# A change to a kernel

A Trainium2 kernel in Tile. Each change is traced through the code before it is run; then its result is given, and at the end why.

## The inputs

From the reference program:

~~~python
D_MODEL = 1024
BATCH = 1
SEQ = 1024
DEPTH = 1
CHUNK = 64
MIX_W = D_MODEL
FOX_W = MIX_W // 2
LRU_W = MIX_W - FOX_W
FOX_HEADS = 8
FOX_HD = FOX_W // FOX_HEADS
LRU_BLOCKS = 8
LRU_BW = LRU_W // LRU_BLOCKS
LRU_C = 8.0
CONV_K = 4
D_FF = 4 * D_MODEL
Q_BLOCK = 128
LN_EPS = 1e-5
DN_ALPHA = (2.0 * DEPTH) ** 0.25
DN_BETA = (8.0 * DEPTH) ** -0.25
Q_OFF = 0
K_OFF = Q_OFF + FOX_W
V_OFF = K_OFF + FOX_W
LX_OFF = V_OFF + FOX_W
LG_OFF = LX_OFF + LRU_W
FG_OFF = LG_OFF + LRU_W
IN_COLS = FG_OFF + FOX_HEADS
kernel_name = "fox_rglru_macaron_deepnorm_block"
_drawn_inputs = setup_inputs
def setup_inputs(seed: int = 0) -> dict:
    key = jax.random.key(seed)
    ks = iter(jax.random.split(key, 32))
    f32 = jnp.float32
    def nrm(shape, scale):
        return jax.random.normal(next(ks), shape, f32) * scale
    d_in, d_ff = D_MODEL ** -0.5, D_FF ** -0.5
    x = jax.random.normal(next(ks), (BATCH, SEQ, D_MODEL), f32)
    w_in = nrm((DEPTH, D_MODEL, IN_COLS), d_in)
    w_in = w_in.at[:, :, V_OFF:V_OFF + FOX_W].multiply(DN_BETA)
    a0 = jax.random.uniform(next(ks), (DEPTH, LRU_W), f32, 0.9, 0.999)
    p = a0 ** (1.0 / LRU_C)
    lru_lambda = jnp.log(p) - jnp.log1p(-p)
    return {
        "x": x,
        "ffn1_w_gate": nrm((DEPTH, D_MODEL, D_FF), d_in),
        "ffn1_w_up": nrm((DEPTH, D_MODEL, D_FF), d_in),
        "ffn1_w_down": nrm((DEPTH, D_FF, D_MODEL), d_ff * DN_BETA),
        "ln1_g": 1.0 + nrm((DEPTH, D_MODEL), 0.02),
        "ln1_b": nrm((DEPTH, D_MODEL), 0.02),
        "w_in": w_in,
        "b_forget": 3.0 + nrm((DEPTH, FOX_HEADS), 0.1),
        "conv_w": nrm((DEPTH, CONV_K, LRU_W), CONV_K ** -0.5),
        "conv_b": nrm((DEPTH, LRU_W), 0.02),
        "rg_wa": nrm((DEPTH, LRU_BLOCKS, LRU_BW, LRU_BW), LRU_BW ** -0.5),
        "rg_ba": nrm((DEPTH, LRU_BLOCKS, LRU_BW), 0.02),
        "rg_wx": nrm((DEPTH, LRU_BLOCKS, LRU_BW, LRU_BW), LRU_BW ** -0.5),
        "rg_bx": nrm((DEPTH, LRU_BLOCKS, LRU_BW), 0.02),
        "lru_lambda": lru_lambda,
        "w_out": nrm((DEPTH, MIX_W, D_MODEL), (MIX_W ** -0.5) * DN_BETA),
        "ln2_g": 1.0 + nrm((DEPTH, D_MODEL), 0.02),
        "ln2_b": nrm((DEPTH, D_MODEL), 0.02),
        "ffn2_w_gate": nrm((DEPTH, D_MODEL, D_FF), d_in),
        "ffn2_w_up": nrm((DEPTH, D_MODEL, D_FF), d_in),
        "ffn2_w_down": nrm((DEPTH, D_FF, D_MODEL), d_ff * DN_BETA),
        "ln3_g": 1.0 + nrm((DEPTH, D_MODEL), 0.02),
        "ln3_b": nrm((DEPTH, D_MODEL), 0.02),
    }
def setup_inputs(seed=0):
    import zlib
    import numpy as np
    out = dict(_drawn_inputs(seed))
    spreads = {}
    factors = {'ln1_g': 2.671,
     'b_forget': 64.0,
     'rg_ba': 30.05,
     'rg_bx': 28.697,
     'ln2_g': 2.831,
     'ln2_b': 2.847,
     'ln3_g': 7.538,
     'ln3_b': 7.769}
    for name, (base, spread) in spreads.items():
        noise = np.random.default_rng([zlib.crc32(name.encode()), seed]).standard_normal(out[name].shape)
        drawn = base * np.exp(spread * noise) if base else spread * noise
        out[name] = __import__('jax').numpy.asarray(drawn.astype(out[name].dtype))
    for name, factor in factors.items():
        out[name] = (out[name] * factor).astype(out[name].dtype)
    return out
~~~

## The kernel

This version passes the check below.

~~~python
import math
from contextlib import ExitStack, contextmanager
import concourse.bass as bass
import concourse.tile as tile
from concourse import mybir
from concourse._compat import with_exitstack
from concourse.masks import make_identity
F32 = mybir.dt.float32
F32R = mybir.dt.float32r
I32 = mybir.dt.int32
AF = mybir.ActivationFunctionType
ALU = mybir.AluOpType
PSUM = bass.MemoryType.PSUM
DRAM = bass.MemoryType.DRAM
P = 128
D = 1024
T = 1024
FF = 4096
KT = D // P
NT = T // P
H = 512
FOX = 512
HEADS = 8
Q_OFF, K_OFF, V_OFF, LX_OFF, LG_OFF, FG_OFF = 0, 512, 1024, 1536, 2048, 2560
ALPHA = 2.0 ** 0.25
EPS = 1e-5
VW = 256 + 2 * HEADS
PRODUCTS = {
    1: (4, ("11", "22", ALU.add), ((0, 0, 1), (1, 1, 1))),
    2: (5, ("11", None, None), ((1, 0, 1), (1, 1, -1))),
    3: (0, ("12", "22", ALU.subtract), ((0, 1, 1), (1, 1, 1))),
    4: (3, ("21", "11", ALU.subtract), ((0, 0, 1), (1, 0, 1))),
    5: (6, ("22", None, None), ((0, 0, -1), (0, 1, 1))),
    6: (1, ("11", "12", ALU.add), ((1, 1, 1),)),
    7: (2, ("21", "22", ALU.add), ((0, 0, 1),)),
}
GELU_C = math.sqrt(2.0 / math.pi)
def f32(ap):
    return ap.bitcast(F32)
class Block:
    def __init__(self, ctx, tc):
        self.tc, self.nc, self.ctx = tc, tc.nc, ctx
        self.n = 0
        self.A, self.xT = {}, {}
        def pool(name, bufs=1, **kw):
            return ctx.enter_context(tc.tile_pool(name=name, bufs=bufs, **kw))
        self.const = pool("const")
        self.rawp = pool("rawp", 2)
        self.rowp = pool("rowp", NT)
        self.small = pool("small", 4)
        self.dram = pool("scr", 1, space=DRAM)
        nc = self.nc
        self.ident = self.const.tile([P, P], F32, name="ident")
        make_identity(nc, self.ident)
        self.eps = self.const.tile([P, 1], F32, name="eps")
        nc.vector.memset(self.eps, EPS)
    @contextmanager
    def pool(self, name, bufs=1, **kw):
        with self.tc.tile_pool(name=self.nm(name), bufs=bufs, reuse_waits="tile", **kw) as p:
            yield p
    @contextmanager
    def banks(self):
        with self.pool("bank", 8, space=PSUM) as ps:
            yield lambda: ps.tile([P, H], F32, tag="b", name=self.nm("b"))
    def fetch(self, dst, src):
        if self.fetched is None:
            self.fetched = self.nc.sync.dma_start(dst, src)
        else:
            with self.tc.issue_after(self.fetched.ins):
                self.fetched = self.nc.sync.dma_start(dst, src)
    def row(self):
        return self.rowp.tile([P, D], F32, tag="row", name=self.nm("row"))
    def rows(self):
        r = {i: self.row() for i in (4, 5, 6, 7, 0, 1, 2, 3)}
        return [r[i] for i in range(NT)]
    def open_acc(self, src, half):
        if half == 0:
            self.acc = self.rows()
        for i in range(4 * half, 4 * half + 4):
            self.fetch(self.acc[i], src[i * P:(i + 1) * P, :])
            self.scale_acc(i)
    def scale_acc(self, i):
        self.nc.gpsimd.tensor_scalar(self.acc[i], self.acc[i], ALPHA, 1.0, op0=ALU.mult, op1=ALU.mult)
    @contextmanager
    def psum(self):
        with self.pool("psS", 2, space=PSUM) as self.psS, self.pool("psA", 4, space=PSUM) as self.psA:
            yield
    def nm(self, s):
        self.n += 1
        return f"{s}_{self.n}"
    def s_tile(self):
        return self.psS.tile([P, 2, H], F32, tag="s", name=self.nm("s"))
    def s_banks(self):
        s = self.s_tile()
        return iter([s[:, 0, :], s[:, 1, :]]).__next__
    def a_tile(self):
        return self.psA.tile([P, H], F32, tag="a", name=self.nm("a"))
    def raw(self, shape):
        return self.rawp.tile(shape, F32, tag="raw", name=self.nm("raw"))
    def split(self, src, shape, pool, tag):
        nc = self.nc
        hi = pool.tile(shape, F32R, tag=tag, name=self.nm("hi"))
        lo = pool.tile(shape, F32R, tag=tag, name=self.nm("lo"))
        nc.scalar.copy(hi, src)
        nc.vector.tensor_tensor(lo, src, f32(hi), ALU.subtract)
        return hi, lo
    def split_ws(self, src, k):
        hi, lo = (self.wsp.tile([P, 4 * VW], F32R, tag="ws", name=self.nm("w"))[:, 0:D].rearrange("p (k c) -> p k c", k=k) for _ in range(2))
        self.nc.scalar.copy(hi, src)
        self.nc.vector.tensor_tensor(lo, src, f32(hi), ALU.subtract)
        return hi, lo
    def mm3(self, out, lhs, rhs, first, last):
        mm = self.nc.tensor.matmul
        (ah, al), (bh, bl) = lhs, rhs
        mm(out, ah, bh, start=first, stop=False)
        mm(out, ah, bl, start=False, stop=False)
        mm(out, al, bh, start=False, stop=last)
    def open_xT(self, pool, half):
        self.xT[half] = [[pool.tile([P, 4, H], F32R, tag=f"w{2 * n + l}", name=self.nm("xT")) for l in range(2)] for n in range(2)]
    def x_parts(self, half, k):
        return tuple(t[:, k % 4, :] for t in self.xT[half][k // 4])
    def to_xT(self, i, in_s):
        nc = self.nc
        cols = slice((i % 4) * P, (i % 4 + 1) * P)
        bank = self.s_banks() if in_s else self.a_tile
        for half in range(2):
            xh, xl = (t[:, :, cols] for t in self.xT[i // 4][half])
            pt = self.transposed(self.acc[i], half, bank)
            nc.scalar.copy(xh, pt)
            self.mark = nc.vector.tensor_tensor(xl, pt, f32(xh), ALU.subtract)
        self.scale_acc(i)
    def load_gb(self, g, b, gb):
        for t, v in zip(gb, (g, b)):
            self.fetch(t, bass.AP(tensor=v.tensor, offset=v.offset, ap=[[0, P], [1, D]]))
        self.nc.gpsimd.tensor_scalar(gb[0], gb[0], -1.0, 1.0, op0=ALU.mult, op1=ALU.mult)
        self.gb = gb
    def layer_norm(self, i, last=NT - 1):
        nc, v, gb = self.nc, self.nc.vector, self.gb
        a = self.acc[i]
        st = self.small.tile([P, 2, 6], F32, tag="st", name=self.nm("st"))
        for j in range(2):
            v.bn_stats(st[:, j, :], a[:, j * H:(j + 1) * H])
        s = self.small.tile([P, 8], F32, tag="ln", name=self.nm("ln"))
        mv, sd, y, w = s[:, 0:2], s[:, 2:3], s[:, 3:4], s[:, 4:5]
        v.bn_aggr(mv, st)
        v.scalar_tensor_tensor(a, a, mv[:, 0:1], gb[0], op0=ALU.subtract, op1=ALU.mult)
        nc.scalar.activation(sd, mv[:, 1:2], AF.Sqrt, bias=self.eps)
        v.tensor_scalar(w, mv[:, 1:2], EPS, 0.5, op0=ALU.add, op1=ALU.mult)
        v.reciprocal(y, sd)
        v.scalar_tensor_tensor(w, y, w, y, op0=ALU.mult, op1=ALU.mult)
        v.scalar_tensor_tensor(y, w, 1.5, y, op0=ALU.subtract, op1=ALU.mult)
        if i != last:
            nc.scalar.activation(a, a, AF.Copy, scale=y)
            nc.gpsimd.tensor_tensor(a, a, gb[1], ALU.add)
        else:
            v.scalar_tensor_tensor(a, a, y, gb[1], op0=ALU.mult, op1=ALU.add)
    def project(self, out, w, half, wsl=slice(0, P)):
        for k in range(KT):
            self.mm3(out, (w[0][:, k, wsl], w[1][:, k, wsl]), self.x_parts(half, k), k == 0, k == KT - 1)
    def down_tile(self, i, f_tiles, scale, halves=(0, 1)):
        ts = slice(i * P, (i + 1) * P)
        for d in halves:
            ds = slice(d * H, (d + 1) * H)
            pa = self.a_tile()
            for n, (h, w) in enumerate(f_tiles):
                self.mm3(pa, tuple(v[:, ts] for v in h), tuple(v[:, ds] for v in w), n == 0, n == len(f_tiles) - 1)
            self.nc.vector.scalar_tensor_tensor(self.acc[i][:, ds], pa, scale, self.acc[i][:, ds], op0=ALU.mult, op1=ALU.add)
    def open_blocks(self, pool, names):
        for n in names:
            t = tuple(pool.tile([P, KT if n == "1" else 4, H], F32R, name=self.nm("A" + n)) for _ in range(2))
            if n == "1":
                self.A["11"] = tuple(v[:, 0:4, :] for v in t)
                self.A["12"] = tuple(v[:, 4:KT, :] for v in t)
            else:
                self.A[n] = t
    def transposed(self, rows, half, bank):
        pt = bank()
        for k in range(4):
            c = (4 * half + k) * P
            self.nc.tensor.transpose(pt[:, k * P:(k + 1) * P], rows[:, c:c + P], self.ident)
        return pt.rearrange("p (k t) -> p k t", t=P)
    def block_parts(self, name, j, src, eng=None):
        hi, lo = (t[:, :, j * P:(j + 1) * P] for t in self.A[name])
        self.nc.scalar.copy(hi, src)
        (eng or self.nc.vector).tensor_tensor(lo, src, f32(hi), ALU.subtract)
    def blocks_1(self, j, rows, bank):
        for half, name in enumerate(("11", "12")):
            self.block_parts(name, j, self.transposed(rows, half, bank))
    def blocks_2(self, rows, bank, tmp):
        nc, v = self.nc, self.nc.vector
        r1, r2 = rows[0:4], rows[4:NT]
        t21, s = [], []
        for j in range(4):
            t21.append(tmp())
            s.append(tmp())
            nc.scalar.copy(t21[j], self.transposed(r2[j], 0, bank))
            a22 = self.transposed(r2[j], 1, bank)
            v.tensor_tensor(s[j], a22, t21[j], ALU.add)
            self.block_parts("s1", j, s[j])
            self.block_parts("22", j, a22)
        yield
        for j in range(4):
            a11, a12 = (self.transposed(r1[j], half, bank) for half in range(2))
            v.tensor_tensor(s[j], s[j], a11, ALU.subtract)
            self.block_parts("s2", j, s[j])
            v.tensor_tensor(t21[j], a11, t21[j], ALU.subtract)
            self.block_parts("s3", j, t21[j], nc.gpsimd)
            v.tensor_tensor(s[j], a12, s[j], ALU.subtract)
            self.block_parts("s4", j, s[j], nc.gpsimd)
            yield
    def gate_up(self, wg, wu, h_d, rows, bank, tp, wsp, aside=None):
        nc, v = self.nc, self.nc.vector
        A = self.A
        views = [w.rearrange("(k p) f -> p k f", p=P) for w in (wg, wu)]
        def block(dt=F32):
            return wsp.tile([P, 4, P], dt, tag="ws", name=self.nm("ws"))
        def weights(pair, n, w):
            r = self.raw([P, KT, 2 * P])
            nc.sync.dma_start(r, views[n][:, :, pair * 2 * P:(pair + 1) * 2 * P])
            b11, b12 = r[:, 0:4, 0:P], r[:, 0:4, P:]
            b21, b22 = r[:, 4:KT, 0:P], r[:, 4:KT, P:]
            def parts(src):
                hi, lo = block(F32R), block(F32R)
                nc.scalar.copy(hi, src)
                v.tensor_tensor(lo, src, f32(hi), ALU.subtract)
                return hi, lo
            def less(x, y):
                t = tp.tile([P, 4, P], F32, tag="t", name=self.nm("t"))
                v.tensor_tensor(t, x, y, ALU.subtract)
                return t
            w["11"] = parts(b11)
            if pair == 0:
                w["21"] = parts(b21)
            yield
            t1 = less(b12, b11)
            w["t1"] = parts(t1)
            if pair == 0:
                t2 = less(b22, t1)
                w["t4"] = parts(less(b21, t2))
                yield
                w["t2"] = parts(t2)
            else:
                t2 = less(b22, t1)
                w["t2"] = parts(t2)
            yield
            w["22"] = parts(b22)
            yield
            w["t3"] = parts(less(b22, b12))
            yield
            if pair:
                w["21"] = parts(b21)
                w["t4"] = parts(less(b21, t2))
        def halves(n):
            t = [self.row() for _ in range((n + 1) // 2)]
            return [t[k // 2][:, k % 2 * H:(k % 2 + 1) * H] for k in range(n)]
        class Matrix:
            def __init__(m):
                m.w = {}
                m.p1, m.p5 = halves(2)
            def product(m, n, a):
                x = bank()
                for k in range(4):
                    self.mm3(x, tuple(t[:, k, :] for t in m.w[n]), tuple(t[:, k, :] for t in A[a]), k == 0, k == 3)
                return x
            def one(m):
                nc.scalar.copy(m.p1, m.product("11", "11"))
            def two(m):
                v.tensor_tensor(m.c[0], m.product("21", "12"), m.p1, ALU.add)
            def five(m):
                nc.scalar.copy(m.p5, m.product("t1", "s1"))
            def six(m):
                v.tensor_tensor(m.u, m.product("t2", "s2"), m.p1, ALU.add)
                v.tensor_tensor(m.c[1], m.u, m.p5, ALU.add)
            def three(m):
                v.tensor_tensor(m.c[1], m.product("22", "s4"), m.c[1], ALU.add)
            def seven(m):
                v.tensor_tensor(m.u, m.product("t3", "s3"), m.u, ALU.add)
                v.tensor_tensor(m.c[3], m.u, m.p5, ALU.add)
            def four(m):
                v.tensor_tensor(m.c[2], m.product("t4", "22"), m.u, ALU.add)
            def four_alone(m):
                nc.scalar.copy(m.c[2], m.product("t4", "22"))
            def seven_four(m):
                m.seven()
                v.tensor_tensor(m.c[2], m.c[2], m.u, ALU.add)
        def silu(g):
            for t in g:
                nc.scalar.activation(t, t, AF.Silu)
        for pair in range(FF // P // 2):
            if pair == 0:
                gate, up = Matrix(), Matrix()
                g0, h0, g1, h1, u = (self.row() for _ in range(5))
                us, s5 = (u[:, 0:H], u[:, H:]), g0[:, 0:H]
            else:
                gate = Matrix()
                g0, g1, ug, h0, h1 = (self.row() for _ in range(5))
                up = Matrix()
                u = self.row()
                us, s5 = (ug[:, 0:H], u[:, 0:H]), ug[:, H:]
            h = h0, h1
            gate.u, up.u = us
            gate.c = [g[:, k * H:(k + 1) * H] for g in (g0, g1) for k in range(2)]
            up.c = [h[n][:, m * H:(m + 1) * H] for m in range(2) for n in range(2)]
            w = [weights(pair, n, m.w) for n, m in enumerate((gate, up))]
            if pair == 0:
                blocks = self.blocks_2(rows, bank, block)
                for x in w:
                    next(x)
                gate.one()
                next(blocks)
                gate.two()
                up.one()
                for x in w:
                    next(x)
                up.two()
                for step in ("five", "four_alone", "six", "three", "seven_four"):
                    for m in (gate, up):
                        getattr(m, step)()
                        next(blocks, None)
                    for x in w:
                        next(x, None)
                silu(gate.c)
            else:
                for x in w:
                    list(x)
                for m in (gate, up):
                    for step in ("one", "two", "five", "six", "three", "seven", "four"):
                        getattr(m, step)()
                    if m is gate:
                        silu(gate.c)
            def finish(pair=pair, gate=gate, up=up, h=h, u=u, s5=s5):
                for x, y in zip(up.c, gate.c):
                    v.tensor_tensor(x, x, y, ALU.mult)
                a11, a12, a21, a22 = up.c
                v.tensor_tensor(s5, a11, a12, ALU.add)
                v.tensor_tensor(u[:, 0:H], a11, a22, ALU.add)
                v.tensor_tensor(u[:, H:], a21, a22, ALU.add)
                v.tensor_tensor(a21, a21, a11, ALU.subtract)
                v.tensor_tensor(a12, a12, a22, ALU.subtract)
                d = h_d[pair // 4][:, pair % 4].rearrange("r p t -> p r t")
                for n, t in enumerate((*h, u)):
                    nc.gpsimd.dma_start(d[:, 2 * n:2 * n + 2], t.rearrange("p (r t) -> p r t", r=2))
                return nc.gpsimd.dma_start(d[:, 6], s5)
            if pair == FF // P // 2 - 1:
                return finish
            store = finish()
            if aside is not None and pair == 2:
                with self.tc.issue_after(store.ins):
                    aside()
    def down_ffn(self, wd, h_d, ln, order, vp, wp, finish, src, hooks, tail, after=None):
        nc, v = self.nc, self.nc.vector
        NQ, last = FF // P // 8, len(order) - 1
        wd_v = wd.rearrange("(q two p) d -> two p q d", two=2, p=P)
        with self.pool("dn_gb") as gp, self.pool("dn_b") as bp, self.pool("dn_t", 3) as tp:
            homes = {"11": bp, "22": vp, "21": wp, "12": wp}
            blocks, raws, banks = {}, {}, {}
            self.fetched = None
            def load(slot):
                if slot >= NQ * len(order):
                    return
                n, q = divmod(slot, NQ)
                idx, (b, c, _), _ = PRODUCTS[order[n]]
                raws[slot] = self.raw([P, 4, H])
                self.fetch(raws[slot], h_d[q][idx].rearrange("f p t -> p f t"))
                for name in (b, c):
                    if name and (name, q) not in blocks:
                        t = blocks[name, q] = homes[name].tile([P, 4, H], F32, tag=f"w{q}", name=self.nm("wd"))
                        j = int(name[1]) - 1
                        self.fetch(t, wd_v[int(name[0]) - 1][:, 4 * q:4 * q + 4, j * H:(j + 1) * H])
            def parts(src):
                t = self.wsp.tile([P, 4 * VW], F32R, tag="ws", name=self.nm("ws"))
                hi, lo = t[:, 0:H], t[:, H:2 * H]
                nc.scalar.copy(hi, src)
                self.mark = v.tensor_tensor(lo, src, f32(hi), ALU.subtract)
                return hi, lo
            def operands(n, f):
                q, j = divmod(f, 4)
                b, c, op = PRODUCTS[order[n]][1]
                x = parts(raws[NQ * n + q][:, j, :])
                y = blocks[b, q][:, j, :]
                if c:
                    t = tp.tile([P, H], F32, tag="t", name=self.nm("t"))
                    (nc.gpsimd if n == last else v).tensor_tensor(t, y, blocks[c, q][:, j, :], op)
                    y = t
                return x, parts(y)
            def product(n, f, t, x, y):
                self.mm3(banks[n][t], tuple(p[:, t * P:(t + 1) * P] for p in x), y, f == 0, f == 4 * NQ - 1)
            def add(n, t, m, j, sign):
                a = self.acc[4 * m + t][:, j * H:(j + 1) * H]
                v.scalar_tensor_tensor(a, banks[n][t], 0.5 * sign, a, op0=ALU.mult, op1=ALU.add)
            def adds(n, t):
                return [lambda c=c: add(n, t, *c) for c in PRODUCTS[order[n]][2]]
            def norm(i):
                self.layer_norm(i)
            def rest():
                with self.tc.issue_after(self.mark.ins):
                    finish()
            def open_gb():
                self.load_gb(*ln, [gp.tile([P, D], F32, name=self.nm("gb")) for _ in range(2)])
            tasks = {(0, 3): [rest], (0, 12): [lambda: self.open_acc(src, 0)], (3, 8): [open_gb]}
            tasks[1, 8] = [lambda: self.open_acc(src, 1)]
            for n in range(last):
                for t in range(4):
                    tasks[n + 1, 2 + t] = adds(n, t)
            for (n, f), g in hooks(norm).items():
                tasks.setdefault((n, f), []).extend(g)
            for slot in range(2):
                load(slot)
            for n in range(len(order)):
                if n % 2 == 0:
                    banks[n] = [self.a_tile() for _ in range(4)]
                else:
                    s = [self.s_tile() for _ in range(2)]
                    banks[n] = [s[t // 2][:, t % 2, :] for t in range(4)]
                held = []
                for f in range(4 * NQ):
                    held.append((f, *operands(n, f)))
                    if n < last or f < 4 * NQ - tail:
                        for t in range(4):
                            product(n, f, t, *held[-1][1:])
                        held = []
                    for g in tasks.get((n, f), []):
                        g()
                    if f % 4 == 3:
                        load(NQ * n + f // 4 + 2)
            for t in range(4):
                for f, x, y in held:
                    product(last, f, t, x, y)
                for g in adds(last, t):
                    g()
                norm(4 + t)
                if after:
                    after(4 + t)
    def log1p_exp_neg_abs(self, pool, x, shape):
        nc = self.nc
        e, z, z2, s = (pool.tile(shape, F32, name=self.nm("lp")) for _ in range(4))
        nc.scalar.activation(e, x, AF.Abs)
        nc.scalar.activation(e, e, AF.Exp, scale=-1.0)
        nc.vector.tensor_scalar(z, e, 2.0, None, op0=ALU.add)
        nc.vector.reciprocal(z, z)
        nc.vector.tensor_tensor(z, z, e, ALU.mult)
        nc.vector.tensor_tensor(z2, z, z, ALU.mult)
        nc.vector.tensor_scalar(s, z2, 1.0 / 17, None, op0=ALU.mult)
        for k in range(7, 0, -1):
            nc.vector.scalar_tensor_tensor(s, s, 1.0 / (2 * k + 1), z2, op0=ALU.add, op1=ALU.mult)
        nc.vector.scalar_tensor_tensor(s, s, 1.0, z, op0=ALU.add, op1=ALU.mult)
        nc.vector.tensor_scalar(s, s, 2.0, None, op0=ALU.mult)
        return s
    def mixer_consts(self, conv_w, conv_b, wa, ba, wx, bx, lam, b_forget, w_in):
        nc, c = self.nc, self.const
        self.cw = c.tile([P, 4, 4], F32, name="cw")
        for k in range(4):
            nc.gpsimd.dma_start(self.cw[:, :, k], conv_w[k].rearrange("(c p) -> p c", p=P))
        vecs = []
        for nme, v in (("cb", conv_b), ("hba", ba.rearrange("b j -> (b j)")), ("hbx", bx.rearrange("b j -> (b j)")), ("lam", lam)):
            t = c.tile([P, 4], F32, name=nme)
            nc.gpsimd.dma_start(t, v.rearrange("(c p) -> p c", p=P))
            vecs.append(t)
        self.cb, self.hba, self.hbx, lam_t = vecs
        for t in (self.hba, self.hbx):
            nc.vector.tensor_scalar(t, t, 0.5, None, op0=ALU.mult)
        self.sp2 = c.tile([P, 4], F32, name="sp2")
        self.spm4 = c.tile([P, 4], F32, name="spm4")
        l1p = self.log1p_exp_neg_abs(c, lam_t, [P, 4])
        nc.vector.tensor_scalar(lam_t, lam_t, -1.0, 0.0, op0=ALU.mult, op1=ALU.max)
        nc.vector.tensor_tensor(l1p, l1p, lam_t, ALU.add)
        nc.vector.tensor_scalar(self.sp2, l1p, 2.0, None, op0=ALU.mult)
        nc.vector.tensor_scalar(self.spm4, l1p, -4.0, None, op0=ALU.mult)
        self.gate_src = [w.rearrange("(c two) i j -> two c i j", two=2) for w in (wa, wx)]
        self.gate_raw = c.tile([P, 2, P], F32, name="gate_raw")
        nc.gpsimd.memset(self.gate_raw, 0.0)
        self.bf = c.tile([P, HEADS], F32, name="bf")
        nc.gpsimd.dma_start(self.bf, bass.AP(tensor=b_forget.tensor, offset=b_forget.offset, ap=[[0, P], [1, HEADS]]))
        wr = c.tile([P, KT, HEADS], F32, name="wfr")
        nc.gpsimd.dma_start(wr, w_in.rearrange("(k p) f -> p k f", p=P)[:, :, FG_OFF:FG_OFF + HEADS])
        self.fgz = c.tile([P, HEADS, NT], F32, name="fgz")
        self.wf = wr
        self.tri = c.tile([P, P], F32, name="tri")
        self.ones = c.tile([P, P], F32, name="ones")
        nc.gpsimd.memset(self.ones, 1.0)
        nc.gpsimd.affine_select(self.tri, self.ones, pattern=[[1, P]], compare_op=ALU.is_ge, fill=0.0, base=0, channel_multiplier=-1)
    def gate_w(self, c, tp):
        raw = self.gate_raw
        for n, src in enumerate(self.gate_src):
            for b in range(2):
                self.nc.gpsimd.dma_start(raw[b * 64:(b + 1) * 64, n, b * 64:(b + 1) * 64], src[b, c])
        return self.split(raw, [P, 2, P], tp, "gw")
    def lru(self, c, half, s, tp, mix, state, between):
        nc, v = self.nc, self.nc.vector
        def tmp(tag, shape=(P, H), dt=F32):
            return tp.tile(list(shape), dt, tag=tag, name=self.nm(tag))
        zx = tp.tile([P, H + 3], F32, tag="zx", name=self.nm("zx"))
        if half == 0:
            v.memset(zx[:, 0:3], 0.0)
        else:
            v.tensor_copy(zx[:, 0:3], state["z"])
        nc.scalar.copy(zx[:, 3:], s[:, 0, :])
        if half == 0:
            state["z"] = self.small.tile([P, 3], F32, tag="zc", name=self.nm("zc"))
            v.tensor_copy(state["z"], zx[:, H:H + 3])
        g = tmp("g")
        nc.scalar.activation(g, s[:, 1, :], AF.Square)
        nc.gpsimd.tensor_scalar(g, g, 0.044715, 1.0, op0=ALU.mult, op1=ALU.add)
        v.tensor_tensor(g, g, s[:, 1, :], ALU.mult)
        nc.scalar.activation(g, g, AF.Tanh, scale=GELU_C)
        v.scalar_tensor_tensor(g, g, 1.0, s[:, 1, :], op0=ALU.add, op1=ALU.mult)
        u = tmp("u")
        v.tensor_scalar(u, zx[:, 3:], self.cw[:, c, 3:4], self.cb[:, c:c + 1], op0=ALU.mult, op1=ALU.add)
        for k in (2, 1, 0):
            v.scalar_tensor_tensor(u, zx[:, k:k + H], self.cw[:, c, k:k + 1], u, op0=ALU.mult, op1=ALU.add)
        uh, ul = tmp("ua", dt=F32R), tmp("ue", dt=F32R)
        nc.scalar.copy(uh, u)
        v.tensor_tensor(ul, u, f32(uh), ALU.subtract)
        between()
        gates = []
        for n in range(2):
            pa = self.a_tile()
            self.mm3(pa, tuple(w[:, n, :] for w in state["w"]), (uh, ul), True, True)
            gates.append(pa)
        t, tg, a, e = tmp("t"), tmp("tg"), tmp("ua"), tmp("ue")
        nc.scalar.activation(t, gates[0], AF.Tanh, bias=self.hba[:, c:c + 1], scale=0.5)
        nc.scalar.activation(tg, gates[1], AF.Tanh, bias=self.hbx[:, c:c + 1], scale=0.5)
        nc.scalar.activation(a, t, AF.Exp, bias=self.spm4[:, c:c + 1], scale=self.spm4[:, c:c + 1])
        nc.scalar.activation(t, t, AF.Tanh, bias=self.sp2[:, c:c + 1], scale=self.sp2[:, c:c + 1])
        v.tensor_scalar(a, a, 0.5, 0.5, op0=ALU.mult, op1=ALU.add)
        v.scalar_tensor_tensor(e, t, 1.0, a, op0=ALU.add, op1=ALU.mult)
        v.scalar_tensor_tensor(e, e, 2.0, a, op0=ALU.subtract, op1=ALU.mult)
        v.scalar_tensor_tensor(a, t, 1.0, e, op0=ALU.subtract, op1=ALU.mult)
        v.scalar_tensor_tensor(tg, tg, 1.0, u, op0=ALU.add, op1=ALU.mult)
        v.tensor_tensor(tg, tg, e, ALU.mult)
        nc.scalar.activation(t, t, AF.Sqrt)
        v.tensor_tensor(tg, tg, t, ALU.mult)
        v.tensor_tensor_scan(e, a, tg, 0.0 if half == 0 else state["h"], ALU.mult, ALU.add)
        if half == 0:
            state["h"] = self.small.tile([P, 1], F32, tag="hc", name=self.nm("hc"))
            v.tensor_copy(state["h"], e[:, H - 1:H])
        v.scalar_tensor_tensor(g, g, -0.5, e, op0=ALU.mult, op1=ALU.mult)
        hs = slice(half * H, (half + 1) * H)
        nc.scalar.copy(mix[0][:, hs], g)
        v.tensor_tensor(mix[1][:, hs], g, f32(mix[0][:, hs]), ALU.subtract)
    def forget(self):
        nc, v, c, z = self.nc, self.nc.vector, self.const, self.fgz
        l1p = self.log1p_exp_neg_abs(c, z, [P, HEADS, NT])
        v.scalar_tensor_tensor(z, z, 0.0, l1p, op0=ALU.min, op1=ALU.subtract)
        pre = l1p
        v.memset(pre[:, :, 0], 0.0)
        for i in range(1, NT):
            v.tensor_tensor(pre[:, :, i], pre[:, :, i - 1], z[:, :, i - 1], ALU.add)
        z, pre = (t.rearrange("p h i -> p (h i)") for t in (z, pre))
        n = HEADS * NT
        pc = self.a_tile()
        nc.tensor.matmul(pc[:, 0:n], self.tri, z, start=True, stop=False)
        nc.tensor.matmul(pc[:, 0:n], self.ones, pre, start=False, stop=True)
        v.tensor_copy(z, pc[:, 0:n])
        pt = self.a_tile()
        nc.tensor.transpose(pt[0:n, 0:P], z, self.ident)
        ct = c.tile([n, P], F32, name="ct")
        v.tensor_copy(ct, pt[0:n, 0:P])
        self.cum_d = self.dram.tile([HEADS, T], F32, name="cum_d")
        nc.sync.dma_start(self.cum_d.rearrange("h (i t) -> (h i) t", t=P), ct)
    def columns(self, w_in, *offs):
        r = self.raw([P, 2, KT, P])
        for n, off in enumerate(offs):
            self.nc.sync.dma_start(r[:, n], w_in.rearrange("(k p) f -> p k f", p=P)[:, :, off:off + P])
        return [self.split_ws(r[:, n], KT) for n in range(2)]
    def mixer_in(self, w_in, lw, qw, later):
        nc = self.nc
        wv = w_in.rearrange("(k p) f -> p k f", p=P)
        self.q_d, self.k_d = (self.dram.tile([HEADS, 2, 64, T], F32, name=f"{n}_d") for n in "qk")
        self.v_d = self.dram.tile([HEADS, T, P], F32, name="v_d")
        self.mix_lru = []
        with self.tc.tile_pool(name="lru_t", bufs=1, reuse_waits="tile") as tp, \
                self.tc.tile_pool(name="lru_g", bufs=4, reuse_waits="tile") as gp, \
                self.tc.tile_pool(name="ev", bufs=3, reuse_waits="tile") as ev:
            def lru_half(c, half):
                s = self.s_tile()
                self.project(s[:, 0, :], lw[0], half)
                self.project(s[:, 1, :], lw[1], half)
                for g in later[:2]:
                    g()
                self.lru(c, half, s, tp, mix, state, lambda: qk_half(c, half))
            def qk_half(c, half):
                s = self.s_tile()
                hs = slice(half * H, (half + 1) * H)
                for n in range(2):
                    self.project(s[:, n, :], qw[n], half)
                for g in later[2:]:
                    g()
                later.clear()
                for n, (scale, dst) in enumerate(zip((-0.125, 1.0), (self.q_d, self.k_d))):
                    hl = [ev.tile([P, H], F32R, tag="ev", name=self.nm("ev")) for _ in range(2)]
                    nc.scalar.activation(hl[0], s[:, n, :], AF.Copy, scale=scale)
                    nc.vector.scalar_tensor_tensor(hl[1], s[:, n, :], scale, f32(hl[0]), op0=ALU.mult, op1=ALU.subtract)
                    for l in range(2):
                        nc.gpsimd.dma_start(dst[2 * c:2 * c + 2, l, :, hs], f32(hl[l]))
            def v_tile(i):
                pa = self.a_tile()
                ts = slice((i % 4) * P, (i % 4 + 1) * P)
                width = VW if cc == 0 else 256
                for k in range(KT):
                    wh, wl = (w[:, k % 4, :] for w in vw[k // 4])
                    xh, xl = (x[:, ts] for x in self.x_parts(i // 4, k))
                    nc.tensor.matmul(pa[:, 0:width], xh, wh[:, 0:width], start=k == 0, stop=False)
                    nc.tensor.matmul(pa[:, 0:256], xh, wl[:, 0:256], start=False, stop=False)
                    nc.tensor.matmul(pa[:, 0:width], xl, wh[:, 0:width], start=False, stop=k == KT - 1)
                if cc == 0:
                    z = self.fgz[:, :, i]
                    nc.vector.tensor_tensor(z, pa[:, 256:256 + HEADS], self.bf, ALU.add)
                    nc.vector.tensor_tensor(z, z, pa[:, 256 + HEADS:VW], ALU.add)
                hl = ev.tile([P, 4, 2, 64], F32R, tag="ev", name=self.nm("evv"))
                pv = pa[:, 0:256].rearrange("p (h d) -> p h d", h=4)
                for par in range(2):
                    hi, lo = hl[:, par::2, par, :], hl[:, par::2, 1 - par, :]
                    nc.scalar.copy(hi, pv[:, par::2, :])
                    nc.vector.tensor_tensor(lo, pv[:, par::2, :], f32(hi), ALU.subtract)
                nc.gpsimd.dma_start(self.v_d[4 * cc:4 * cc + 4, i * P:(i + 1) * P].rearrange("h t d -> t h d"),
                                  f32(hl.rearrange("p h l d -> p h (l d)")))
            for c in range(4):
                mix = tuple(self.hp.tile([P, T], F32R, tag="h", name=self.nm("mix")) for _ in range(2))
                self.mix_lru.append(mix)
                if c == 0:
                    with self.tc.issue_after(self.mark.ins):
                        state = {"w": self.gate_w(c, gp)}
                else:
                    state = {"w": self.gate_w(c, gp)}
                if c:
                    lw = self.columns(w_in, LX_OFF + c * P, LG_OFF + c * P)
                    qw = self.columns(w_in, Q_OFF + c * P, K_OFF + c * P)
                for half in range(2):
                    lru_half(c, half)
                if c % 2 == 0:
                    continue
                cc = c // 2
                r = self.raw([P, KT, 2 * P])
                nc.sync.dma_start(r, wv[:, :, V_OFF + cc * 256:V_OFF + (cc + 1) * 256])
                vw = []
                for g in range(2):
                    ks = slice(4 * g, 4 * g + 4)
                    hi, lo = (self.wsp.tile([P, 4, VW], F32R, tag="ws", name=self.nm("wv")) for _ in range(2))
                    nc.scalar.copy(hi[:, :, 0:256], r[:, ks, :])
                    nc.vector.tensor_tensor(lo[:, :, 0:256], r[:, ks, :], f32(hi[:, :, 0:256]), ALU.subtract)
                    if cc == 0:
                        f = hi[:, :, 256:VW]
                        nc.scalar.copy(f[:, :, 0:HEADS], self.wf[:, ks, :])
                        nc.vector.tensor_tensor(f[:, :, HEADS:], self.wf[:, ks, :], f32(f[:, :, 0:HEADS]), ALU.subtract)
                    vw.append((hi, lo))
                for i in range(NT):
                    v_tile(i)
                if cc == 0:
                    self.forget()
    def out_w(self, w_out, row0):
        wv = w_out.rearrange("(f p) d -> p f d", p=P)
        for c in range(2):
            r = self.raw([P, 2, D])
            f0 = row0 // P + 2 * c
            self.nc.sync.dma_start(r, wv[:, f0:f0 + 2, :])
            for j in range(2):
                yield tuple(t[:, 0, :] for t in self.split_ws(r[:, j:j + 1, :], 1))
    def attention(self, w_out, mixp, ln, normed):
        nc, v = self.nc, self.nc.vector
        mm = nc.tensor.matmul
        lru_tiles = list(zip(self.mix_lru, self.out_w(w_out, FOX)))
        with self.pool("att_p", 3) as pp, self.pool("att_t", 1) as tp, self.pool("att_pt", 6) as ptp, self.pool("att_qk", 2, side="right") as qkp:
            def load(h):
                cum = qkp.tile([P, T], F32, tag="cum", name=self.nm("cum"))
                q, kh, kl = (qkp.tile([P, T], F32R, tag=t, name=self.nm(t)) for t in ("q", "kh", "kl"))
                vt = qkp.tile([P, NT, P], F32R, tag="v", name=self.nm("v"))
                nc.sync.dma_start(f32(q), self.q_d[h].rearrange("l d t -> (l d) t"))
                for j in range(2):
                    rows = slice(64 * j, 64 * j + 64)
                    nc.sync.dma_start(f32(kh[rows]), self.k_d[h, 0])
                    nc.sync.dma_start(f32(kl[rows]), self.k_d[h, 1])
                nc.sync.dma_start(f32(vt), self.v_d[h].rearrange("(j p) d -> p j d", p=P))
                row = self.cum_d[h:h + 1, :]
                nc.sync.dma_start(cum, bass.AP(tensor=row.tensor, offset=row.offset, ap=[[0, P], [1, T]]))
                return q, kh, kl, vt, cum
            def probs(h, i):
                q, kh, kl, _, cum = heads[h]
                n = (i + 1) * P
                ts = slice(i * P, n)
                s = self.s_tile()
                for bank in range((n + H - 1) // H):
                    c1 = min(max(n - bank * H, 256), H)
                    cols = slice(bank * H, bank * H + c1)
                    mm(s[:, bank, 0:c1], q[:, ts], kh[:, cols], start=True, stop=False)
                    mm(s[:, bank, 0:c1], q[:, ts], kl[:, cols], start=False, stop=True)
                sf = s.rearrange("p b c -> p (b c)")
                p = pp.tile([P, T], F32, tag="p", name=self.nm("p"))
                nc.gpsimd.affine_select(cum[:, ts], cum[:, ts], pattern=[[-1, P]], compare_op=ALU.is_ge, fill=1e30, base=0, channel_multiplier=1)
                m = self.small.tile([P, 4], F32, tag="m", name=self.nm("m"))
                v.tensor_tensor_reduce(p[:, 0:n], sf[:, 0:n], cum[:, 0:n], 1.0, 3e38, ALU.add, ALU.min, m[:, 1:2])
                nc.scalar.activation(p[:, 0:n], p[:, 0:n], AF.Exp, bias=m[:, 1:2], scale=-1.0, accum_out=m[:, 2:3])
                v.reciprocal(m[:, 3:4], m[:, 2:3])
                nc.gpsimd.tensor_scalar(p[:, 0:n], p[:, 0:n], m[:, 3:4], 1.0, op0=ALU.mult, op1=ALU.mult)
                return p
            def to_pT(h, i, p):
                if i % 2:
                    pts[h, i // 2] = [tuple(ptp.tile([P, 4, 256], F32R, tag="pt", name=self.nm("pt")) for _ in range(2))
                                      for _ in range((i + 4) // 4)]
                for g in range((i + 4) // 4):
                    js = range(4 * g, min(4 * g + 4, i + 1))
                    pa = self.a_tile()
                    for j in js:
                        nc.tensor.transpose(pa[:, (j % 4) * P:(j % 4 + 1) * P], p[:, j * P:(j + 1) * P], self.ident)
                    w = len(js)
                    pav = pa.rearrange("p (j t) -> p j t", j=4)[:, 0:w, :]
                    hi, lo = (x[:, 0:w, (i % 2) * P:(i % 2 + 1) * P] for x in pts[h, i // 2][g])
                    nc.scalar.copy(hi, pav)
                    v.tensor_tensor(lo, pav, f32(hi), ALU.subtract)
            def values(h, qt):
                vt = heads[h][3]
                b = h % 2
                rows, rest = slice(64 * b, 64 * b + 64), slice(64 - 64 * b, P - 64 * b)
                pv = self.a_tile()
                last = 2 * qt + 1
                for j in range(last + 1):
                    ps = slice(P, 256) if j == last else slice(0, 256)
                    for l in range(2):
                        mm(pv[:, ps], vt[:, j, :], pts[h, qt][j // 4][l][:, j % 4, ps], start=j == 0 and l == 0, stop=j == last and l == 1)
                cols = slice(qt * 256, (qt + 1) * 256)
                t = outs[h // 2]
                nc.scalar.copy(t[rows, cols], pv[rest, 0:256])
                v.tensor_tensor(t[rows, cols], t[rows, cols], pv[rows, 0:256], ALU.add)
                if b:
                    hi, lo = (x[:, cols] for x in mixes[h // 2])
                    nc.scalar.copy(hi, t[:, cols])
                    v.tensor_tensor(lo, t[:, cols], f32(hi), ALU.subtract)
                    if qt == 0 and h < HEADS - 1:
                        for l in range(2):
                            nc.gpsimd.dma_start(mix_d[h // 2][l], f32(mixes[h // 2][l]))
            heads, pts, ps, outs, mixes = {}, {}, {}, {}, {}
            mix_d = [self.dram.tile([2, P, T], F32, name=f"mix{c}_d") for c in range(3)]
            units = [(h, i) for h in range(HEADS - 2) for i in reversed(range(NT))]
            units += [(6 + h, i) for h, i in ((0, 7), (0, 6), (0, 5), (0, 4), (1, 7), (1, 6), (0, 3), (0, 2),
                                              (1, 5), (1, 4), (0, 1), (0, 0), (1, 3), (1, 2), (1, 1), (1, 0))]
            tiles, mix, w_fox, w_steps = [], [], [], self.out_w(w_out, 0)
            MIXES = 46, 48, 52
            fill = [(i, d) for i in range(NT) for d in range(2)]
            AHEAD = 3
            heads[0] = load(0)
            def out_tile():
                i, d = tiles.pop(0)
                self.down_tile(i, list(zip(mix + [mixes[3]], w_fox)), 1.0, (d,))
                if d:
                    self.layer_norm(i, 0)
                    normed(i)
            for n in range(len(units) + AHEAD + 1):
                if n < len(units):
                    h, i = units[n]
                    if i == 5 and h < 6 or (h, i) == (6, 6):
                        heads[h + 1] = load(h + 1)
                    if i == NT - 1:
                        if h % 2 == 0:
                            outs[h // 2] = tp.tile([P, T], F32, tag="o", name=self.nm("o"))
                        else:
                            mixes[h // 2] = tuple(mixp.tile([P, T], F32R, tag="h", name=self.nm("mix")) for _ in range(2))
                    ps[n] = probs(h, i)
                if 0 <= n - AHEAD < len(units):
                    to_pT(*units[n - AHEAD], ps.pop(n - AHEAD))
                if 0 <= n - AHEAD - 1 < len(units):
                    h, i = units[n - AHEAD - 1]
                    if i % 2 == 0:
                        values(h, i // 2)
                        if h == HEADS - 1:
                            tiles += [(i + 1, 0), (i + 1, 1), (i, 0), (i, 1)]
                if fill and (n < 6 or n % 4 == 0):
                    i, d = fill.pop(0)
                    self.down_tile(i, lru_tiles, 1.0, (d,))
                if 45 <= n < 53 and n % 2:
                    w_fox.append(next(w_steps))
                if n in MIXES:
                    mix.append(tuple(self.hp.tile([P, T], F32R, tag="h", name=self.nm("mix")) for _ in range(2)))
                    for l in range(2):
                        nc.sync.dma_start(f32(mix[-1][l]), mix_d[len(mix) - 1][l])
                    if len(mix) == 3:
                        self.load_gb(*ln, [self.hp.tile([P, T], F32, tag="h", name=self.nm("gb")) for _ in range(2)])
                if tiles:
                    out_tile()
            return tiles, out_tile
@with_exitstack
def kernel_body(
    ctx: ExitStack,
    tc: tile.TileContext,
    x, ffn1_w_gate, ffn1_w_up, ffn1_w_down, ln1_g, ln1_b, w_in, b_forget, conv_w, conv_b,
    rg_wa, rg_ba, rg_wx, rg_bx, lru_lambda, w_out, ln2_g, ln2_b,
    ffn2_w_gate, ffn2_w_up, ffn2_w_down, ln3_g, ln3_b,
    out,
):
    nc = tc.nc
    blk = Block(ctx, tc)
    xf = x[0]
    h_d = [[blk.dram.tile([7, 4, P, H], F32, name=f"h{n}{q}_d") for q in range(4)] for n in range(2)]
    x2_d = blk.dram.tile([T, D], F32, name="x2_d")
    REST = ("s1", "s2", "s4", "s3")
    with blk.pool("xl", side="right") as xl, blk.pool("x1") as x1, blk.pool("gu_t", 4) as tp, blk.pool("x22") as x22, \
            blk.pool("gu_ws", 16) as wsp, blk.banks() as bank:
        blk.open_blocks(x1, ("1",))
        blk.open_blocks(x22, ("22",))
        blk.open_blocks(xl, ("s3", "s4", "s1", "s2"))
        rows = blk.rows()
        for i in range(NT):
            if i < 4:
                nc.sync.dma_start(rows[i], xf[i * P:(i + 1) * P, :])
            else:
                nc.gpsimd.dma_start(rows[i], xf[i * P:(i + 1) * P, :])
        for j in range(4):
            blk.blocks_1(j, rows[j], bank)
        finish = blk.gate_up(ffn1_w_gate[0], ffn1_w_up[0], h_d[0], rows, bank, tp, wsp, lambda: blk.mixer_consts(
            conv_w[0], conv_b[0], rg_wa[0], rg_ba[0], rg_wx[0], rg_bx[0], lru_lambda[0], b_forget[0], w_in[0]))
    with blk.psum():
        left = ExitStack()
        blk.wsp = left.enter_context(blk.pool("mx_ws", 8))
        with blk.pool("dn_v", side="right") as vp, blk.pool("dn_w", side="right") as wp:
            first = []
            def hooks(norm):
                def xT(i, in_s):
                    return lambda: blk.to_xT(i, in_s)
                def lru_columns():
                    first.append(blk.columns(w_in[0], LX_OFF, LG_OFF))
                n = [lambda i=i: norm(i) for i in range(4)]
                return {
                    (6, 0): [lambda: blk.open_xT(vp, 0)], (6, 4): [n[0]], (6, 6): [n[1]], (6, 7): [xT(0, True)], (6, 8): [n[2]],
                    (6, 9): [xT(1, True)], (6, 10): [n[3]], (6, 11): [xT(2, True)], (6, 12): [xT(3, True)], (6, 13): [lru_columns],
                }
            blk.down_ffn(ffn1_w_down[0], h_d[0], (ln1_g[0], ln1_b[0]), (5, 2, 1, 4, 7, 3, 6), vp, wp, finish, xf, hooks, 0)
            blk.open_xT(wp, 1)
            first.append(blk.columns(w_in[0], Q_OFF, K_OFF))
            blk.hp = left.enter_context(blk.pool("mx", 8))
            blk.mixer_in(w_in[0], *first, [lambda i=i: blk.to_xT(i, False) for i in range(4, NT)])
        mp = left.enter_context(blk.pool("mxp", 2))
        blk.fetched = None
        tiles, out_tile = blk.attention(w_out[0], mp, (ln2_g[0], ln2_b[0]),
                      lambda i: nc.gpsimd.dma_start(x2_d[(i + 4) % NT * P:((i + 4) % NT + 1) * P, :], blk.acc[i]))
        rows = blk.acc[4:] + blk.acc[:4]
        right = ExitStack()
        xr = right.enter_context(blk.pool("xr", side="right"))
        wsp = right.enter_context(blk.pool("gu_ws", 16, side="right"))
        blk.open_blocks(xr, ("22", "1"))
        for j in range(4):
            if tiles:
                out_tile()
            blk.blocks_1(j, rows[j], blk.s_banks())
        while tiles:
            out_tile()
        left.close()
    with blk.pool("xl") as xl, blk.pool("gu_t", 4) as tp, blk.banks() as bank:
        blk.open_blocks(xl, REST)
        finish = blk.gate_up(ffn2_w_gate[0], ffn2_w_up[0], h_d[1], rows, bank, tp, wsp)
    right.close()
    with blk.psum(), blk.pool("dn_ws", 10) as blk.wsp, blk.pool("dn_v", side="right") as vp, blk.pool("dn_w", side="right") as wp:
        def store(i):
            t = (i + 4) % NT
            nc.sync.dma_start(out[0, t * P:(t + 1) * P, :], blk.acc[i])
        def hooks(norm):
            n = [lambda i=i: (norm(i), store(i)) for i in range(4)]
            return {(6, 5): [n[0]], (6, 7): [n[1]], (6, 9): [n[2]], (6, 11): [n[3]]}
        blk.down_ffn(ffn2_w_down[0], h_d[1], (ln3_g[0], ln3_b[0]), (5, 2, 1, 4, 7, 3, 6), vp, wp, finish, x2_d, hooks, 5, store)
_INS = ['x', 'ffn1_w_gate', 'ffn1_w_up', 'ffn1_w_down', 'ln1_g', 'ln1_b', 'w_in', 'b_forget', 'conv_w', 'conv_b',
        'rg_wa', 'rg_ba', 'rg_wx', 'rg_bx', 'lru_lambda', 'w_out', 'ln2_g', 'ln2_b',
        'ffn2_w_gate', 'ffn2_w_up', 'ffn2_w_down', 'ln3_g', 'ln3_b']
_OUTS = [((1, T, D), 'float32')]
def kernel(**inputs):
    import numpy as _np
    import concourse.bacc as _bacc
    import concourse.tile as _tile
    from concourse import mybir as _mybir
    from concourse.bass_utils import run_bass_kernel_spmd as _run
    nc = _bacc.Bacc("TRN2", target_bir_lowering=False, num_devices=1)
    arrays, args = {}, []
    for name in _INS:
        a = _np.ascontiguousarray(inputs[name])
        arrays[f"in_{name}_dram"] = a
        args.append(nc.dram_tensor(f"in_{name}_dram", a.shape, _mybir.dt.from_np(a.dtype), kind="ExternalInput").ap())
    for i, (shape, dtype) in enumerate(_OUTS):
        dt = _mybir.dt.from_np(_np.dtype(dtype))
        args.append(nc.dram_tensor(f"out_{i}_dram", shape, dt, kind="ExternalOutput").ap())
    with _tile.TileContext(nc) as tc:
        kernel_body(tc, *args)
    r = _run(nc, [arrays], core_ids=[0])
    return r.results[0]["out_0_dram"]
~~~

## The check

Each version is built for the chip and then run in the instruction-level simulator with its race detector on. The run must end, and the outputs must be finite and agree with the reference within bounds. A version can fail by a data race, a semaphore race, a deadlock, NaN or inf, wrong values, a read of memory that it has not written, or a refusal by the build. The simulator fills memory that was never written with NaN and refuses most reads of bytes that still belong to an earlier tile. Tile gives a tile its slot at its first write; tiles of one tag take their slots in the order in which the code first writes them, while other ready work may be reordered; a deadlock over slots is found when the kernel is built.

## Change 1, to the kernel above

~~~diff
--- before.py
+++ after.py
@@ -843,7 +843,7 @@
         while tiles:
             out_tile()
         left.close()
-    with blk.pool("xl") as xl, blk.pool("gu_t", 4) as tp, blk.banks() as bank:
+    with blk.pool("xl") as xl, blk.pool("gu_t", 1) as tp, blk.banks() as bank:
         blk.open_blocks(xl, REST)
         finish = blk.gate_up(ffn2_w_gate[0], ffn2_w_up[0], h_d[1], rows, bank, tp, wsp)
     right.close()
~~~

### Trace

1. The diff has one hunk, in the second feed-forward block of `kernel_body`: the pool `gu_t`, bound to `tp`, goes from 4 buffers to 1. No instruction, shape or index is altered. The pool holds one tag, "t", SBUF tiles of `[P, 4, P]` F32, which is 4·128·4 = 2048 bytes per partition. Its slots drop from 4 to 1, so 8192 bytes become 2048 bytes. The first block opens its own `gu_t` with 4 buffers and is not touched.

2. Space. The pool shrinks by 6144 bytes per partition and everything else keeps its size. No allocation can fail from this, so the sum is skipped.

3. Who uses `tp` in `gate_up`? Only `less`: `t = tp.tile([P, 4, P], F32, tag="t", ...)` followed by `v.tensor_tensor(t, x, y, ALU.subtract)`. The temporaries of `blocks_2` come from `block`, which draws from `wsp` under tag "ws", 16 slots, unchanged. `parts` draws its `hi, lo` from `wsp` too. All of tag "t" is therefore the sequence of `less` calls, each first written by its own subtract.

4. First trip, pair 0. `w = [weights(pair, n, m.w) ...]` makes two generators, gate and up. The first `for x in w: next(x)` runs each to its first `yield`: the load, `w["11"]` and `w["21"]`. No `less` call is reached, so the slot is free. The matmuls of `gate.one()`, `gate.two()` and `up.one()` need only those parts.

5. The second `next` on the gate generator runs `t1 = less(b12, b11)`. The single slot goes to gate's t1 at that subtract. Then `w["t1"] = parts(t1)` reads t1 twice, on ScalarE for `hi` and on VectorE for `lo`. Neither needs a slot of tag "t", and 16 "ws" slots serve their outputs.

6. Next in the same step: `t2 = less(b22, t1)`, that is `v.tensor_tensor(t2, b22, t1, ALU.subtract)`. Its output is a new tile of tag "t", and its second input is t1. Question: can t1's slot be free when t2 is first written? t1 is given up only after all of its accessors, and this subtract is one of them. With one slot, the subtract must wait for t1's release, while t1's release must wait for the subtract. The cycle consists of one instruction and one slot.

7. Does anything open that cycle? An in-place write would need the output to be the same tile as t1, as in `v.tensor_tensor(t21[j], a11, t21[j], ALU.subtract)` elsewhere. Here `less` calls `tp.tile` afresh each time, so t2 is a separate tile. Reordering other ready work does not help: t1 is first written before t2 in code order, and t1's reader is the write of t2. With 4 buffers t2 simply took slot 1.

8. Later places for completeness. `w["t4"] = parts(less(b21, t2))` has the same form: the new tile reads t2, which would hold the slot, and t2 is read again after the yield by `w["t2"] = parts(t2)`. Between those, the up generator's `t1 = less(b12, b11)` would also want the slot held by gate's t2.

9. Middle and last trips, pairs 1 to 15. `list(x)` drains gate's generator, and `t2 = less(b22, t1)` appears in the `else` branch with the same two live tiles. t2 then lives past `less(b22, b12)` to the final `parts(less(b21, t2))`, so three tiles overlap in need. The 16 pairs all have the cycle, but pair 0 meets it first.

10. Races and values: fewer slots only add waits, so no unordered access and no altered arithmetic follow from this hunk.

11. Weighing. The finding of step 6 holds on every schedule, since the subtract that allocates t2 is itself the last thing that t1's release needs. Nothing earlier in the kernel is altered. The forecast is a slot deadlock over tag "t" of the second `gu_t`, expected when the kernel is built, at the first `less(b22, t1)` of the second block.

Verdict before the run: it deadlocks (chance of passing: 2 in 100).

### Result

The version deadlocked.

~~~text
DeadlockException: Deadlock detected!
Tile raw_2356_13060 (needed by I-13061, InstDMACopy from kernel.py::219) is waiting for a slot of tag 'raw' of pool 'rawp' (bufs=2); all of that tag's slots are held by raw_2272_12609, raw_2277_12619.
Tile t_2304_12749 (needed by I-12750, InstTensorTensor from kernel.py::229) is waiting for a slot of tag 't' of pool 'gu_t_2255' (bufs=1); all of that tag's slots are held by t_2301_12743.
If the tiles on a line above must be live at the same time, raise bufs= for their tag or give some of them another tag.
  line 877, in kernel: with _tile.TileContext(nc) as tc:
~~~

## Trying a fix

Step 6 found this: t_2304_12749, a subtract's output, waits for the only slot of gu_t_2255, held by t_2301_12743, which that subtract reads. The raw_2356_13060 line likely follows from it. A repair must let one tile serve each chain, including steps 8 and 9.

~~~diff
--- before.py
+++ after.py
@@ -225,6 +225,7 @@
                 v.tensor_tensor(lo, src, f32(hi), ALU.subtract)
                 return hi, lo
-            def less(x, y):
-                t = tp.tile([P, 4, P], F32, tag="t", name=self.nm("t"))
+            def less(x, y, t=None):
+                if t is None:
+                    t = tp.tile([P, 4, P], F32, tag="t", name=self.nm("t"))
                 v.tensor_tensor(t, x, y, ALU.subtract)
                 return t
@@ -235,11 +236,11 @@
             t1 = less(b12, b11)
             w["t1"] = parts(t1)
+            t2 = less(b22, t1, t1)
             if pair == 0:
-                t2 = less(b22, t1)
-                w["t4"] = parts(less(b21, t2))
+                w["t4"] = parts(less(b21, t2, t2))
                 yield
-                w["t2"] = parts(t2)
+                t2 = less(b12, b11)
+                w["t2"] = parts(less(b22, t2, t2))
             else:
-                t2 = less(b22, t1)
                 w["t2"] = parts(t2)
             yield
@@ -250,5 +251,7 @@
             if pair:
                 w["21"] = parts(b21)
-                w["t4"] = parts(less(b21, t2))
+                t2 = less(b12, b11)
+                t2 = less(b22, t2, t2)
+                w["t4"] = parts(less(b21, t2, t2))
         def halves(n):
             t = [self.row() for _ in range((n + 1) // 2)]
~~~

Each chain now overwrites its own tile and ends before the next tile of tag t is written; t2 is recomputed from the unchanged raw weights with the same subtractions, so values stay equal. The single buffer stays. The order of ws tiles is unchanged. The remaining risk is a wait across tags: in pair 0 the up parts of t4 need ws slots freed by up.two, which comes later in code but needs no tile of tag t. A pass is likely. Chance of passing: 88 in 100.

The patched version passed the check.

The run confirms that one slot carries the rewritten chains, with both deadlock lines gone; the patched version was not run on a chip. The patch cures the fault and keeps the pool at 1. It adds waits: `t2 = less(b22, t1, t1)` must wait until `parts` has read t1, and in the second block each fresh tile of tag "t" must wait for the last use of the tile before it. The other in-place subtracts follow no `parts` on the value that they overwrite. It adds two subtracts per matrix and pair, also in the first block, whose four buffers did not need them. The edits were run only together. A repair need not let one tile serve each chain, as the try says: the message also offers more buffers or another tag. Overwriting in place is what lets the tag stay at one slot.

## Why change 1 failed

An instruction that first writes one tile while reading another tile of the same tag needs two slots. Its output waits for a free slot, and the slot of its input is released only after all accessors of that tile, the instruction among them. The rule comes from Tile's slot allocation at first write. Before the change, four buffers protected these lines: unpatched, pair 0 needs at most three at once, gate's t2 beside up's t1 and t2.

On a chip. The build stops while the instructions are being ordered, so no program exists and nothing reaches a chip.

The trace in hindsight. The forecast was right, and by the right cause. Step 6 decided it, and step 11 named the right place: the first `less(b22, t1)` of the second block.

Step 9 is false in "three tiles overlap in need" for pairs 1 to 15. In these pairs the unpatched code needs at most two at once: t1 with t2, t2 with the t3 temporary, or t2 with the t4 temporary, since `list(x)` drains one generator before the other. Three are needed at once only in pair 0. One slot fails under either count.

The patched version shows that one slot is enough once no subtract of the chain reads a second tile of tag "t" and each tile's last read comes, in code order, before the first write of the next. The recomputed t2 serves the second condition.

To carry over. When a pool's `bufs` is cut, look for an instruction that first writes one tile of a tag while reading another tile of that tag; the tag then needs at least two slots, plus one for each further tile of the tag whose remaining reads cannot run before that instruction, unless the instruction can write in place.
